# A change to a kernel

A Trainium2 kernel in raw Bass for eight cores. Each change is traced through the code before it is run; then its result is given, and at the end why.

## The inputs

From the reference program:

~~~python
D_MODEL = 1024
BATCH = 1
SEQ = 1024
DEPTH = 1
M_HEADS = 4
M_HEAD_DIM = 128
M_WIDTH = M_HEADS * M_HEAD_DIM
M_CONV = 4
M_CHUNK = 64
A_HEADS = 8
A_NOPE = 64
A_ROPE = 32
A_V = 64
A_QK = A_NOPE + A_ROPE
A_Q_RANK = 256
A_KV_RANK = 128
A_WIDTH = A_HEADS * A_V
ROPE_THETA = 10000.0
Q_BLOCK = 128
D_FF = ((8 * D_MODEL + 3 * 256 - 1) // (3 * 256)) * 256
NORM_EPS = 1e-6
IN_SIZES = (M_WIDTH, M_WIDTH, M_WIDTH, M_WIDTH, M_HEADS, M_HEADS,
            A_Q_RANK, A_KV_RANK, A_ROPE, D_MODEL, D_MODEL)
D_IN = sum(IN_SIZES)
kernel_name = "hybrid_mlstm_mla_gated_block"
_drawn_inputs = setup_inputs
def setup_inputs(seed: int = 0) -> dict:
    key = jax.random.key(seed)
    ks = jax.random.split(key, 24)
    f32 = jnp.float32
    nrm = lambda k, shape, s: jax.random.normal(k, shape, f32) * s
    gain = lambda k, shape: 1.0 + 0.02 * jax.random.normal(k, shape, f32)
    L = DEPTH
    x = jax.random.normal(ks[0], (BATCH, SEQ, D_MODEL), f32)
    c = jax.random.normal(ks[1], (BATCH, D_MODEL), f32)
    offs = jax.random.randint(ks[2], (BATCH, 1), 0, 1024, dtype=jnp.int32)
    positions = (offs + jnp.arange(SEQ, dtype=jnp.int32)[None, :]).astype(jnp.int32)
    return {
        "x": x,
        "c": c,
        "positions": positions,
        "w_ada": nrm(ks[3], (L, D_MODEL, 6 * D_MODEL), 0.5 * D_MODEL ** -0.5),
        "b_ada": nrm(ks[4], (L, 6 * D_MODEL), 0.02),
        "g_mix": gain(ks[5], (L, D_MODEL)),
        "w_in": nrm(ks[6], (L, D_MODEL, D_IN), D_MODEL ** -0.5),
        "conv_w": nrm(ks[7], (L, M_CONV, 2 * M_WIDTH), M_CONV ** -0.5),
        "conv_b": nrm(ks[8], (L, 2 * M_WIDTH), 0.02),
        "b_igate": nrm(ks[9], (L, M_HEADS), 0.1),
        "b_fgate": jnp.linspace(3.0, 6.0, M_HEADS, dtype=f32)[None, :] + nrm(ks[10], (L, M_HEADS), 0.1),
        "g_mhead": gain(ks[11], (L, M_WIDTH)),
        "g_q_lat": gain(ks[12], (L, A_Q_RANK)),
        "w_uq": nrm(ks[13], (L, A_Q_RANK, A_HEADS * A_QK), A_Q_RANK ** -0.5),
        "g_kv_lat": gain(ks[14], (L, A_KV_RANK)),
        "w_ukv": nrm(ks[15], (L, A_KV_RANK, A_HEADS * (A_NOPE + A_V)), A_KV_RANK ** -0.5),
        "w_branch_m": nrm(ks[16], (L, M_WIDTH, D_MODEL), M_WIDTH ** -0.5),
        "w_branch_a": nrm(ks[17], (L, A_WIDTH, D_MODEL), A_WIDTH ** -0.5),
        "w_out": nrm(ks[18], (L, D_MODEL, D_MODEL), D_MODEL ** -0.5),
        "g_ffn": gain(ks[19], (L, D_MODEL)),
        "w_ffn_in": nrm(ks[20], (L, D_MODEL, 2 * D_FF), D_MODEL ** -0.5),
        "w_ffn_out": nrm(ks[21], (L, D_FF, D_MODEL), D_FF ** -0.5),
        "g_final": gain(ks[22], (D_MODEL,)),
    }
def setup_inputs(seed=0):
    import zlib
    import numpy as np
    out = dict(_drawn_inputs(seed))
    spreads = {}
    factors = {'b_ada': 3.092,
     'g_mix': 8.0,
     'conv_b': 193.711,
     'b_igate': 64.0,
     'g_mhead': 30.894,
     'g_q_lat': 8.0,
     'w_uq': 3.002,
     'g_kv_lat': 8.0,
     'g_ffn': 8.0,
     'g_final': 23.348}
    for name, (base, spread) in spreads.items():
        noise = np.random.default_rng([zlib.crc32(name.encode()), seed]).standard_normal(out[name].shape)
        drawn = base * np.exp(spread * noise) if base else spread * noise
        out[name] = __import__('jax').numpy.asarray(drawn.astype(out[name].dtype))
    for name, factor in factors.items():
        out[name] = (out[name] * factor).astype(out[name].dtype)
    return out
~~~

## The kernel

This version passes the check below. Parts that the changes do not touch are left out, as marked.

~~~python
from contextlib import ExitStack
import numpy as np
import concourse.bass as bass
from concourse import mybir
F32, F32R, I32 = mybir.dt.float32, mybir.dt.float32r, mybir.dt.int32
ALU, ACT, AX = mybir.AluOpType, mybir.ActivationFunctionType, mybir.AxisListType
P = 128
BANK = 512
CORES = 8
S = 1024
D = 1024
NC = S // P
OWN = NC - 1
KT = D // P
MH, MD = 4, 128
MW = MH * MD
CONV = 4
VA = MD + 2
AH, NOPE, ROPE, AV = 8, 64, 32, 64
AQK = NOPE + ROPE
QR, KVR = 256, 128
AW = AH * AV
FF = ((8 * D + 3 * 256 - 1) // (3 * 256)) * 256
FT = FF // P
EPS = 1e-6
NEG = -1e30
HALO = P + CONV
C_K, C_V, C_O, C_I, C_F = MW, 2 * MW, 3 * MW, 4 * MW, 4 * MW + MH
C_QL = C_F + MH
C_KVL = C_QL + QR
C_KR = C_KVL + KVR
C_GATE = C_KR + ROPE
LKR, LF, LI, LW = KVR, KVR + ROPE, KVR + ROPE + MH, KVR + ROPE + 2 * MH
PW = 1024
P_KM, P_LV, P_V, P_QM, P_QL, P_OM, P_G, P_BM, P_BA, P_OUT, P_FI = 0, 4, 7, 11, 15, 17, 21, 37, 41, 45, 53
FB = FF // 256
P_FO = P_FI + 4 * FB
NPANEL = P_FO + FT
LVW, LVK, VW = LW + MD, 3, (MH - 1) * MD
RAW, XP, XRAW, SLOTS = 4, 4, 8, 4
NADA = 6 * KT
def run(first, n):
    return tuple(range(first, first + n))
def ada(first, n):
    return run(NPANEL + first, n)
LOAD_X = (*ada(0, 2), P_KM, *ada(2, 2))
LOAD_KEYS = (*ada(4, 2), P_KM + 1, *ada(6, 4), P_KM + 2, *ada(10, 2), P_KM + 3, *ada(12, 4))
XPIECES = KT // 2
PIECES = ((0, 0, 1), (1, 0, 1), (0, 1, 2), (1, 1, 2), *((k, 0, 2) for k in range(2, KT)))
POOL_LOW = tuple(n for n, (k, _, _) in enumerate(PIECES) if k in (3, 5, 7))
POOL_PANELS = run(P_KM + 1, 3)
LOAD_VALUES = (*run(P_LV, 3), *ada(16, 2), P_V, *run(P_QM, 4), *run(P_QL, 2), *ada(18, 4), P_V + 1, P_V + 2, *ada(22, 3), P_V + 3, *ada(25, 3),
               *run(P_OM, 4), *run(P_G, 4))
LOAD_GATES = (*run(P_G + 4, 4), *ada(28, 2), *run(P_G + 8, 4), *ada(30, 2))
LOAD_LAST_GATES = (*run(P_G + 12, 4), *ada(32, 2), *run(P_BM, 2))
LOAD_BRANCH = (*ada(34, 2), P_BM + 2, *ada(36, 2), P_BM + 3, *ada(38, 6), *run(P_BA, 4))
LOAD_TAIL = (*ada(44, 4), *run(P_OUT, NPANEL - P_OUT))
LOADS = ((run(0, RAW + XP), LOAD_X + LOAD_KEYS + LOAD_VALUES + LOAD_GATES), (run(0, RAW), LOAD_LAST_GATES),
         (run(0, RAW) + run(RAW + XP, XRAW), LOAD_BRANCH + LOAD_TAIL))
def places():
    where, last, turns, position = {}, {}, {}, 0
    for slots, loads in LOADS:
        for n in loads:
            slot = min(slots, key=lambda i: last[i][0] if i in last else -1)
            where[n] = (slot, turns.get(slot, 0), last[slot][1] if slot in last else None)
            last[slot] = (position, n)
            turns[slot] = turns.get(slot, 0) + 1
            position += 1
    return where
COLS = {}
# ... lines 71 to 73 left out
NCOLS = sum(n for _, n in COLS.values())
R_MH, R_BG = 0, MW
NROWS = R_BG + 2 * MH
K_ID, K_TMASK, K_TRIS, K_TRII, K_INV = 0, P, 2 * P, 3 * P, 4 * P
K_GMASK = K_INV + ROPE // 2
K_VALID, K_QVALID = K_GMASK + NC, K_GMASK + 2 * NC
NCONST = K_QVALID + HALO
VORDER = (3, 4, 5, 6, 7, 0, 1, 2)
WHERE = places()
SCALE = AQK ** -0.5
HALVES = (slice(0, BANK), slice(BANK, D))
TURN = (6.28125, 1.93500518798828125e-3, 3.0192172958656e-7)
MAGIC = 1.5 * 2.0 ** 23
# ... lines 87 to 104 left out
    def __init__(self, eng, sem, n=0):
        self.eng, self.sem, self.n = eng, sem, n
    def then(self, ins):
        ins.then_inc(self.sem, 1)
        self.n += 1
        return ins
    def wait(self):
        self.eng.wait_ge(self.sem, self.n)
def col(m, name, n=0):
    return m.cols[:, COLS[name][0] + n:COLS[name][0] + n + 1]
def kn(ap, k):
    return ap.rearrange("p (k n) -> p k n", k=k)
def bc(ap, n):
    return ap.unsqueeze(2).broadcast_to([ap.shape[0], ap.shape[1], n])
def width(n):
    return LVK * LVW if P_LV <= n < P_V else 2 * VW if P_V <= n < P_QM else PW
def raw(m, n):
    slot, w = WHERE[n][0], width(n)
    return m.raw[:, slot, 0:w] if slot < RAW else m.xp[:, slot - RAW, 0:w] if slot < RAW + XP else m.xraw[:, slot - RAW - XP, 0:w]
def landed(eng, m, n):
    slot, turn, _ = WHERE[n]
    earlier = 1 if RAW + XP <= slot < RAW + XP + 2 * XPIECES else 0
    eng.wait_ge(m.raw_landed[slot], 16 * (turn + earlier + 1))
def whole(n):
    return P_QM <= n < P_BM
def nth(n):
    return n if n < P_QM else n - (P_BM - P_QM)
def load(sp, m, n):
    slot, _, last = WHERE[n]
    if last is not None:
        if whole(last):
            sp.wait_ge(m.raw_used, last - P_QM + 1)
        elif last >= NPANEL:
            sp.wait_ge(m.ada_done, last - NPANEL + 1)
        else:
            sp.wait_ge(m.w_lo, nth(last) + 1)
    src = m.io.w_ada[n - NPANEL] if n >= NPANEL else m.io.panels[n, :, 0:width(n)]
    sp.dma_start(raw(m, n), src).then_inc(m.raw_landed[slot], 16)
def ada_dot(dve, m, i):
    w = raw(m, NPANEL + i)
    landed(dve, m, NPANEL + i)
    dve.scalar_tensor_tensor(out=w, in0=w, scalar=1.0, in1=m.csil[:, :], op0=ALU.mult, op1=ALU.mult,
                             accum_out=m.ada[:, i:i + 1]).then_inc(m.ada_done, 1)
def split_hi(act, m, n):
    landed(act, m, n)
    if nth(n) >= SLOTS:
        act.wait_ge(m.w_used, nth(n) - SLOTS + 1)
    act.activation(m.whi[:, nth(n) % SLOTS, 0:width(n)], raw(m, n), ACT.Copy).then_inc(m.w_hi, 1)
def split_lo(dve, m, n):
    dve.wait_ge(m.w_hi, nth(n) + 1)
    if nth(n) >= SLOTS:
        dve.wait_ge(m.w_used, nth(n) - SLOTS + 1)
    dve.tensor_tensor(m.wlo[:, nth(n) % SLOTS, 0:width(n)], raw(m, n), m.whi[:, nth(n) % SLOTS, 0:width(n)],
                      ALU.subtract).then_inc(m.w_lo, 1)
def panel(m, n, k):
    return kn(m.whi[:, nth(n) % SLOTS, 0:width(n)], k), kn(m.wlo[:, nth(n) % SLOTS, 0:width(n)], k)
def panel_ready(pe, m, n):
    pe.wait_ge(m.w_lo, nth(n) + 1)
def product(pe, out, lhs, rhs, start, stop):
    pe.matmul(out, lhs[0], rhs[0], start=start, stop=False)
    pe.matmul(out, lhs[0], rhs[1], start=False, stop=False)
    return pe.matmul(out, lhs[1], rhs[0], start=False, stop=stop)
def banks(m, n, w=BANK):
    return m.ps[:, n * BANK:n * BANK + w]
def whole_columns(pe, m, x, bank, n, k0, kn_, n0, start, stop):
    landed(pe, m, n)
    w = kn(raw(m, n), kn_)
    for k in range(kn_):
        mm = pe.matmul(banks(m, bank, n0), x[:, k0 + k, :], w[:, k, :], start=start and k == 0, stop=stop and k == kn_ - 1)
    mm.then_inc(m.raw_used, 1)
def stage_project(nc, m, io):
    with ExitStack() as ctx:
        alloc = lambda name, shape, dt=F32: ctx.enter_context(nc.sbuf_tensor(name, shape, dt))
        sem = lambda name: nc.alloc_semaphore(name)
# ... lines 179 to 189 left out
        sq = alloc("sq", [P, 2, QR])
        squares = temp.rearrange("p s (k n) -> p s k n", k=2)
        rot = m.gos[:, :].rearrange("p (a t n) -> p a t n", a=4, t=NC)
        u_late = m.u_late
# ... lines 194 to 198 left out
        c_landed = sem("c_landed")
        c_sig, c_sil, c_spread, c_ready = sem("c_sig"), sem("c_sil"), sem("c_spread"), sem("c_ready")
        sq_act, sq_dve, sq_used = (sem(n) for n in ("sq_act", "sq_dve", "sq_used"))
        ms_ready, rms_ready, rms_spread, rms_wide = (sem(n) for n in ("ms_ready", "rms_ready", "rms_spread", "rms_wide"))
        ready = sem("pool_ready")
        x_scaled, u_ready, u_wide, ulo_ready, ulo_pool = (sem(n) for n in ("x_scaled", "u_ready", "u_wide", "ulo_ready", "ulo_pool"))
# ... lines 205 to 212 left out
        def tokens(n):
            return slice(PIECES[n][1] * BANK, PIECES[n][2] * BANK)
        def low_ready(eng, n):
            mine = sum(i in POOL_LOW for i in range(n + 1))
            if n in POOL_LOW:
                eng.wait_ge(ulo_pool, mine)
            else:
                eng.wait_ge(ulo_ready, n + 1 - mine)
        def low_all_ready(eng):
            eng.wait_ge(ulo_ready, len(PIECES) - len(POOL_LOW))
            eng.wait_ge(ulo_pool, len(POOL_LOW))
        def on_sync(sp):
            sp.dma_start(csil[0:1, :], io.c).then_inc(c_landed, 16)
            def half_of_x(half):
                for j in range(XPIECES):
                    sp.dma_start(xs[:, 2 * j:2 * j + 2, half * BANK:(half + 1) * BANK], io.xt[half, j]).then_inc(x_landed[half * XPIECES + j], 16)
            half_of_x(0)
            sp.dma_start(m.ident, io.const[:, K_ID:K_ID + P]).then_inc(const_landed, 16)
            sp.dma_start(m.cols[:, :], io.cols).then_inc(cols_landed, 16)
            for n in LOAD_X:
                load(sp, m, n)
            half_of_x(1)
            for n in LOAD_KEYS:
                load(sp, m, n)
                if n == P_KM + 2:
                    sp.dma_start(m.const[:, P:NCONST], io.const[:, P:NCONST]).then_inc(const_landed, 16)
                    sp.dma_start(pos_i[:, :], io.positions).then_inc(pos_landed, 16)
            sp.dma_start(m.rows[:, :], io.rows.partition_broadcast(P)).then_inc(rows_landed, 16)
            for n in LOAD_VALUES:
                load(sp, m, n)
        def on_pool(pool):
            own = Count(pool, m.pool_own)
            pool.memset(m.ones[:, :], 1.0).then_inc(ready, 1)
            pool.memset(m.neghalf[:, :], -0.5).then_inc(ready, 1)
            for s in range(2):
                pool.memset(conv[:, s, 0:CONV], 0.0).then_inc(ready, 1)
            for half in range(2):
                pool.wait_ge(ms_ready, 4 * half + 4)
                pool.tensor_tensor(m.stat[:, NC + 4 * half:NC + 4 * half + 4], m.stat[:, 4 * half:4 * half + 4], m.neghalf[:, 0:4], ALU.pow).then_inc(rms_ready, 1)
            def u_low(n):
                k, c = PIECES[n][0], tokens(n)
                pool.wait_ge(u_wide, sum(i in POOL_LOW for i in range(n + 1)))
                pool.tensor_tensor(ulo[:, k, c], xs[:, k, c], uhi[:, k, c], ALU.subtract).then_inc(ulo_pool, 1)
            for n, i in enumerate(POOL_LOW):
                split_lo(pool, m, POOL_PANELS[n])
                u_low(i)
            pool.wait_ge(u_ready, len(PIECES))
            low_all_ready(pool)
            pool.memset(m.vaug[:, :, :, MD:VA], 1.0).then_inc(ready, 1)
            pool.tensor_tensor(u_late, uhi[:, :, S - HALO:S], ulo[:, :, S - HALO:S], ALU.add).then_inc(late_ready, 1)
            step = lambda ins: (own.then(ins), own.wait())
            inv = m.const[:, K_INV:K_INV + ROPE // 2].unsqueeze(1).broadcast_to([P, NC, ROPE // 2])
            part_of_turns = rot[:, 0:2, :, :].rearrange("p a t n -> p a (t n)")
            pool.wait_ge(pos_ready, 1)
            pool.wait_ge(const_landed, 32)
            for half in range(2):
                step(pool.tensor_tensor(kn(ang[:, half, :], NC), bc(pos[:, :], ROPE // 2), inv, ALU.mult))
# ... lines 270 to 277 left out
            pool.tensor_scalar(ang[:, :, :], ang[:, :, :], 3.1415925, -3.1415925, ALU.min, ALU.max).then_inc(ang_ready, 1)
            s = m.stat[:, 2 * NC:3 * NC]
            pool.wait_ge(lat_sq, NC)
            step(pool.tensor_scalar(s, s, 1.0 / KVR, EPS, ALU.mult, ALU.add))
            pool.tensor_tensor(m.stat[:, 3 * NC:4 * NC], s, m.neghalf[:, 0:NC], ALU.pow).then_inc(lat_rms, 1)
            s = m.stat[:, 4 * NC:4 * NC + 1]
            pool.wait_ge(ql_sq, 1)
            step(pool.tensor_scalar(s, s, 1.0 / QR, EPS, ALU.mult, ALU.add))
            pool.tensor_tensor(m.stat[:, 4 * NC + 1:4 * NC + 2], s, m.neghalf[:, 0:1], ALU.pow).then_inc(ql_rms, 1)
            m.pool_steps = own.n
        def on_act(act):
            own = Count(act, m.act_own)
            act.wait_ge(c_landed, 16)
            act.activation(crow, csil[0:1, :], ACT.Sigmoid).then_inc(c_sig, 1)
            def spread(half):
                act.wait_ge(rms_spread, half + 1)
                act.activation(rms[:, half * BANK:(half + 1) * BANK], banks(m, 1 + 2 * half), ACT.Copy).then_inc(rms_wide, 1)
            def high_part(n):
                k, c = PIECES[n][0], tokens(n)
                act.wait_ge(x_scaled, n + 1)
                act.activation(uhi[:, k, c], xs[:, k, c], ACT.Identity, bias=aff[:, KT + k:KT + k + 1]).then_inc(u_ready, 1)
                if n in POOL_LOW:
                    act.activation(xs[:, k, c], xs[:, k, c], ACT.Identity, bias=aff[:, KT + k:KT + k + 1]).then_inc(u_wide, 1)
            for i in range(2 * XPIECES):
                half, j = divmod(i, XPIECES)
                act.wait_ge(x_landed[i], 16)
                if i >= 2:
                    act.wait_ge(sq_used, i - 1)
                n = 1 if half == 0 else 2
                act.activation(squares[:, i % 2, 0:n, :], xs[:, 2 * j:2 * j + n, half * BANK:(half + 1) * BANK], ACT.Square).then_inc(sq_act, 1)
                if i == 1:
                    act.wait_ge(c_spread, 1)
                    for half, c in enumerate(HALVES):
                        act.activation(csil[:, c], banks(m, 4 + 2 * half), ACT.Copy).then_inc(c_ready, 1)
                if i == XPIECES - 1:
                    split_hi(act, m, P_KM)
                    spread(0)
                    high_part(0)
                    high_part(1)
            spread(1)
            for n in range(2, len(PIECES)):
                high_part(n)
                k = PIECES[n][0]
                if n >= 3 and k in (1, 3, 5):
                    split_hi(act, m, P_KM + (k + 1) // 2)
                if k == 6:
                    act.wait_ge(pos_landed, 16)
                    act.activation(pos[:, :], pos_i[:, :], ACT.Copy).then_inc(pos_ready, 1)
            def keys_in(t):
                act.wait_ge(*((km_done, t + 1) if t < 3 else (m.w_used, P_KM + 4)))
                if t >= 2:
                    act.wait_ge(conv_acc, t - 1)
                else:
                    act.wait_ge(ready, 4)
                    act.wait_ge(sq_used, 2 * XPIECES)
                act.activation(temp[:, t % 2, :], banks(m, 2 * t, S), ACT.Copy).then_inc(km_copied, 1)
            def conv_first(t):
                act.wait_ge(km_drained, t + 1)
                act.activation(m.kt[:, t, :], conv[:, t % 2, 1:1 + S], ACT.Identity, scale=col(m, "conv_w", MH + t), bias=col(m, "conv_b", MH + t)).then_inc(conv_tap, 1)
            def conv_silu(t):
                act.wait_ge(conv_acc, t + 1)
                act.activation(m.kt[:, t, :], m.kt[:, t, :], ACT.Silu).then_inc(m.kt_ready, 1)
            def latent(t):
                if t == 0:
                    act.wait_ge(ready, 5)
                act.wait_ge(*((lat_done, t + 1) if t < 7 else (m.w_used, P_V)))
                act.activation(m.lat[:, t, :], banks(m, t, LW), ACT.Copy).then_inc(lat_drained, 1)
                act.activation(m.vaug[:, t, 0, 0:MD], banks(m, t)[:, LW:LVW], ACT.Copy).then_inc(v0_drained, 1)
            def values(i):
                t = VORDER[i]
                act.wait_ge(*((v_done, i + 1) if i < 7 else (m.w_used, P_V + 4)))
                act.activation(m.vaug[:, t, 1:MH, 0:MD], kn(banks(m, t, VW), MH - 1), ACT.Copy).then_inc(m.v_drained, 1)
            def high(first, n):
                for p in range(first, first + n):
                    split_hi(act, m, p)
            high(P_LV, 3)
            keys_in(0)
# ... lines 355 to 370 left out
            for t in range(NC):
                if t >= 2:
                    act.wait_ge(lat_sq, t - 1)
                act.activation(sq[:, t % 2, 0:KVR], m.lat[:, t, 0:KVR], ACT.Square, accum_out=m.stat[:, 2 * NC + t:2 * NC + t + 1]).then_inc(lat_sq, 1)
            conv_silu(3)
            act.wait_ge(late_ready, 1)
# ... lines 377 to 380 left out
            act.wait_ge(lat_sq, NC)
            act.activation(sq[:, 0, :], m.qlat[:, :], ACT.Square, accum_out=m.stat[:, 4 * NC:4 * NC + 1]).then_inc(ql_sq, 1)
            act.wait_ge(g_ready, 1)
            own.then(act.activation(gt[:, :, :], gx[:, :, :], ACT.Abs))
# ... lines 385 to 390 left out
            for t in range(NC):
                act.activation(m.ckv[:, t, :], m.ckv[:, t, :], ACT.Copy, scale=m.stat[:, 3 * NC + t:3 * NC + t + 1]).then_inc(m.ckv_ready, 1)
            act.wait_ge(ang_ready, 1)
            act.activation(m.cs[:, :, :], ang[:, :, :], ACT.Sin).then_inc(sin_ready, 1)
            high(P_V + 2, 1)
            act.wait_ge(ql_rms, 1)
            act.activation(m.qlat[:, :], m.qlat[:, :], ACT.Copy, scale=m.stat[:, 4 * NC + 1:4 * NC + 2]).then_inc(m.qlat_ready, 1)
            high(P_V + 3, 1)
            act.wait_ge(conv_acc, 5)
# ... lines 400 to 402 left out
        def on_dve(dve):
            own = Count(dve, m.dve_own, m.dve_steps)
            def step(ins):
                own.then(ins)
                own.wait()
            dve.wait_ge(c_sig, 1)
            dve.tensor_tensor(crow, crow, csil[0:1, :], ALU.mult).then_inc(c_sil, 1)
            def dots(first, n):
                for i in range(first, first + n):
                    ada_dot(dve, m, i)
            def affine(k):
                dve.wait_ge(m.ada_done, 2 * k + 2)
                dve.tensor_tensor(aff[:, KT + k:KT + k + 1], m.ada[:, 2 * k:2 * k + 1], col(m, "b_sh1", k), ALU.add).then_inc(aff_ready, 1)
                dve.scalar_tensor_tensor(out=aff[:, k:k + 1], in0=m.ada[:, 2 * k + 1:2 * k + 2], scalar=col(m, "b_sc1", k), in1=col(m, "g_mix", k),
                                         op0=ALU.add, op1=ALU.mult).then_inc(aff_ready, 1)
            def scaled(n):
                k, c = PIECES[n][0], tokens(n)
                dve.wait_ge(rms_wide, PIECES[n][2])
                dve.wait_ge(aff_ready, 2 * k + 2)
                for j in range(PIECES[n][1], PIECES[n][2]):
                    dve.wait_ge(x_landed[j * XPIECES + k // 2], 16)
                dve.scalar_tensor_tensor(out=xs[:, k, c], in0=xs[:, k, c], scalar=aff[:, k:k + 1], in1=rms[:, c], op0=ALU.mult, op1=ALU.mult).then_inc(x_scaled, 1)
            def u_low(n):
                k, c = PIECES[n][0], tokens(n)
                dve.wait_ge(u_ready, n + 1)
                dve.scalar_tensor_tensor(out=ulo[:, k, c], in0=xs[:, k, c], scalar=aff[:, KT + k:KT + k + 1], in1=uhi[:, k, c],
                                         op0=ALU.add, op1=ALU.subtract).then_inc(ulo_ready, 1)
            def low(first, n):
                for p in range(first, first + n):
                    split_lo(dve, m, p)
            def mean_square(half):
                dve.wait_ge(sq_used, XPIECES * (half + 1))
                for t in range(4):
                    dve.tensor_scalar(m.stat[:, 4 * half + t:4 * half + t + 1], banks(m, 2 * t + 1)[:, half:half + 1], 1.0 / D, EPS, ALU.mult, ALU.add).then_inc(ms_ready, 1)
            for j in range(XPIECES):
                dve.wait_ge(x_landed[j], 16)
                if j >= 2:
                    dve.wait_ge(sq_used, j - 1)
                x = xs[:, 2 * j + 1, 0:BANK]
                dve.tensor_tensor(squares[:, j % 2, 1, :], x, x, ALU.mult).then_inc(sq_dve, 1)
            dve.wait_ge(cols_landed, 16)
            c = COLS["b_sc1"][0]
            dve.tensor_scalar(m.cols[:, c:c + 2 * KT], m.cols[:, c:c + 2 * KT], 1.0, None, ALU.add).then_inc(b_ready, 1)
            dve.wait_ge(c_ready, 2)
            dve.wait_ge(b_ready, 1)
            mean_square(0)
            dots(0, 2)
            affine(0)
            scaled(0)
            low(P_KM, 1)
            u_low(0)
            dots(2, 2)
            affine(1)
            scaled(1)
            u_low(1)
            mean_square(1)
            scaled(2)
            scaled(3)
            u_low(2)
            for n in range(4, len(PIECES)):
                k = PIECES[n][0]
                dots(2 * k, 2)
                affine(k)
                scaled(n)
                if n - 1 not in POOL_LOW:
                    u_low(n - 1)
            if len(PIECES) - 1 not in POOL_LOW:
                u_low(len(PIECES) - 1)
            def keys_in(t):
                dve.wait_ge(km_copied, t + 1)
                dve.wait_ge(const_landed, 32)
                last = kn(temp[:, t % 2, :], NC)[:, :, P - CONV + 1:P]
                dve.tensor_tensor(last, last, bc(m.const[:, K_VALID:K_VALID + NC], CONV - 1), ALU.mult).then_inc(km_drained, 1)
            def taps(t, out, src, width, first):
                for j in range(1, CONV):
                    w = col(m, "conv_w", j * 2 * MH + t)
                    ins = dve.scalar_tensor_tensor(out=out, in0=src[:, first + j:first + j + width], scalar=w, in1=out, op0=ALU.mult, op1=ALU.add)
                    if j < CONV - 1:
                        step(ins)
                return ins
            def keys_conv(t):
                dve.wait_ge(conv_tap, t + 1)
                dve.wait_ge(km_drained, t + 1)
                taps(MH + t, m.kt[:, t, :], conv[:, t % 2, :], S, 1).then_inc(conv_acc, 1)
            dve.wait_ge(ready, 4)
            dve.wait_ge(m.w_lo, P_LV)
            low(P_LV, 3)
            dots(16, 2)
            keys_in(0)
            keys_in(1)
# ... lines 493 to 498 left out
            keys_conv(3)
            dots(18, 2)
            dve.wait_ge(lat_drained, NC)
            dve.wait_ge(rows_landed, 16)
# ... lines 503 to 526 left out
            dve.sem_inc(m.lf_ready, 1)
            dots(20, 2)
            low(P_V + 1, 1)
            dve.wait_ge(sin_ready, 1)
# ... lines 531 to 537 left out
            dve.tensor_tensor(m.kr[:, :, ROPE // 2:ROPE], rot[:, 2, :, :], rot[:, 3, :, :], ALU.add).then_inc(m.kr_ready, 1)
            dots(22, 2)
            low(P_V + 2, 1)
            dots(24, 1)
            low(P_V + 3, 1)
            dots(25, 3)
            m.dve_steps = own.n
        def on_pe(pe):
            pe.wait_ge(ready, 4)
            pe.wait_ge(c_sil, 1)
            for half, c in enumerate(HALVES):
                mm = pe.matmul(banks(m, 4 + 2 * half), m.ones[0:1, :], crow[:, c], start=True, stop=True)
            mm.then_inc(c_spread, 1)
            def sum_squares(i):
                half, j = divmod(i, XPIECES)
                if i == 0:
                    pe.wait_ge(ready, 1)
                pe.wait_ge(sq_act, i + 1)
                if half == 0:
                    pe.wait_ge(sq_dve, j + 1)
                for k in range(2):
                    for t in range(4):
                        mm = pe.matmul(banks(m, 2 * t + 1)[:, half:half + 1], squares[:, i % 2, k, t * P:(t + 1) * P], m.ones[:, 0:1],
                                       start=j + k == 0, stop=j == XPIECES - 1 and k == 1)
                mm.then_inc(sq_used, 1)
            def spread(half):
                pe.wait_ge(const_landed, 16)
                pe.wait_ge(rms_ready, half + 1)
                for t in range(4):
                    mm = pe.matmul(banks(m, 1 + 2 * half)[:, t * P:(t + 1) * P], m.stat[:, NC + 4 * half + t:NC + 4 * half + t + 1].broadcast_to([P, P]), m.ident,
                                   start=True, stop=True)
                mm.then_inc(rms_spread, 1)
            u = lambda k, c0, w: (uhi[:, k, c0:c0 + w], ulo[:, k, c0:c0 + w])
            def keys(t, half, k):
                w = [x[:, k % 2, t * P:(t + 1) * P] for x in panel(m, P_KM + k // 2, 2)]
                return product(pe, banks(m, 2 * t + half), w, u(k, half * BANK, BANK), k == 0, k == KT - 1)
            for i in range(XPIECES):
                sum_squares(i)
            spread(0)
            for n, (k, first, last) in enumerate(PIECES):
                if n == 0:
                    panel_ready(pe, m, P_KM)
                    pe.wait_ge(c_ready, 2)
                elif k % 2 == 0 and k:
                    panel_ready(pe, m, P_KM + k // 2)
                if n == 1:
                    sum_squares(XPIECES)
                elif n == 2:
                    for i in range(XPIECES + 1, 2 * XPIECES):
                        sum_squares(i)
                    spread(1)
                    pe.wait_ge(rms_wide, 2)
                low_ready(pe, n)
                for t in range(4):
                    for half in range(first, last):
                        mm = keys(t, half, k)
                    if k == KT - 1 and t < 3:
                        mm.then_inc(km_done, 1)
                if k % 2 and last == 2:
                    mm.then_inc(m.w_used, 1)
            for g in range(2):
                for j in range(3):
                    if g == 0:
                        panel_ready(pe, m, P_LV + j)
                    w = panel(m, P_LV + j, LVK)
                    ks = range(LVK * j, min(LVK * (j + 1), KT))
                    for t in range(4 * g, 4 * g + 4):
                        if j == 0 and t % 2 == 0:
                            pe.wait_ge(km_drained, t // 2 + 1)
                        for k in ks:
                            mm = product(pe, banks(m, t, LVW), u(k, t * P, P), [x[:, k % LVK, :] for x in w], k == 0, k == KT - 1)
                        if j == 2 and t < NC - 1:
                            mm.then_inc(lat_done, 1)
                    if g:
                        mm.then_inc(m.w_used, 1)
            pe.wait_ge(late_ready, 1)
            for first in range(2):
                for j in range(4):
                    landed(pe, m, P_QM + j)
                    w = kn(raw(m, P_QM + j), 2)
                    for t in (first, first + 2):
                        if j == 0 and first == 0:
                            pe.wait_ge(v0_drained, t // 2 + 1)
                        for k in range(2):
                            mm = pe.matmul(banks(m, t // 2)[:, t % 2 * HALO:(t % 2 + 1) * HALO], w[:, k, t * P:(t + 1) * P], u_late[:, 2 * j + k, :],
                                           start=j + k == 0, stop=j == 3 and k == 1)
                    if first:
                        mm.then_inc(m.raw_used, 1)
# ... lines 626 to 640 left out
def stage_mix(nc, m, io):
    with ExitStack() as ctx:
        alloc = lambda name, shape, dt=F32: ctx.enter_context(nc.sbuf_tensor(name, shape, dt))
        sem = lambda name: nc.alloc_semaphore(name)
# ... lines 645 to 647 left out
        KH, KL, QL, ONE = 0, 2 * ROPE, ROPE, 3 * ROPE
# ... lines 649 to 679 left out
        def on_sync(sp):
            sp.wait_ge(m.w_used, P_QM)
            sp.dma_start(wuq[:, :, :], io.w_uq.rearrange("(k p) n -> p k n", p=P)).then_inc(w_landed, 16)
            sp.dma_start(wukt[:, :, :], io.w_ukt).then_inc(w_landed, 16)
            sp.dma_start(wuv[:, :, :], io.w_uv).then_inc(w_landed, 16)
            sp.dma_start(kmask, io.kmask).then_inc(w_landed, 16)
            for n in LOAD_GATES + LOAD_LAST_GATES:
                load(sp, m, n)
            sp.wait_ge(num_done, 1)
            for n in LOAD_BRANCH:
                load(sp, m, n)
        def on_pool(pool):
            pool.wait_ge(m.z_drained, 2)
            pool.wait_ge(m.rows_landed, 16)
            pool.tensor_tensor(m.gos[:, :], m.gos[:, :], m.rows[:, R_MH:R_MH + MW], ALU.mult).then_inc(gos_ready, 1)
            for t in range(NC):
                pool.wait_ge(st_ready, t + 1)
                pool.wait_ge(d_ready, t + 1)
                pool.tensor_tensor(st[:, t, :], st[:, t, :], dd[:, t % 4, :], ALU.mult).then_inc(sw_ready, 1)
            pool.wait_ge(var_ready, 1)
            pool.tensor_tensor(var[:, :], var[:, :], m.neghalf[:, 0:MH], ALU.pow).then_inc(rms_ready, 1)
        def on_act(act):
# ... lines 702 to 705 left out
            act.activation(eye[:, :], m.ident, ACT.Copy)
            act.activation(qr[ONE:ONE + 1, :, :], m.ones[ONE:ONE + 1, :].unsqueeze(1).broadcast_to([1, AH, P]), ACT.Copy).then_inc(mask_ready, 1)
            for half in range(2):
                act.wait_ge(ckvt_done, half + 1)
# ... lines 710 to 713 left out
            def scores_t(t):
                act.wait_ge(st_done, t + 1)
                act.activation(st[:, t, :], banks(m, 3), ACT.Copy, scale=MD ** -0.5).then_inc(st_ready, 1)
            def gate(i):
                act.wait_ge(m.raw_used, P_G + 4 * i + 4 - P_QM)
                act.activation(m.gsig[:, i * BANK:(i + 1) * BANK], banks(m, 1), ACT.Copy).then_inc(g_drained, 1)
            def decays(t):
                act.wait_ge(*((rb_ready, 1) if t < OWN else (rbm_ready, 1)))
                src = rb if t < OWN else rbm
                if t >= 4:
                    act.wait_ge(sw_ready, t - 3)
                for h in range(MH):
                    ins = act.activation(dd[:, t % 4, h * P:(h + 1) * P], src[:, h * P:(h + 1) * P], ACT.Exp, bias=a_[:, t, h:h + 1])
                ins.then_inc(d_ready, 1)
# ... lines 728 to 762 left out
            def turned(h):
                act.wait_ge(t_done, 2 * h + 1)
                if h >= 4:
                    act.wait_ge(pv_done, h // 2 - 1)
                act.activation(pt[:, 0:4, (h % 4) * P:(h % 4 + 1) * P], kn(banks(m, 4), 4), ACT.Copy).then_inc(t_act, 1)
            def latent_out(g):
                act.wait_ge(pv_done, g + 1)
                act.activation(olat[:, g, :], banks(m, 6, 2 * P), ACT.Copy, scale=col(m, "g_kv")).then_inc(olat_ready, 1)
# ... lines 771 to 793 left out
        def on_dve(dve):
            own = Count(dve, m.dve_own, m.dve_steps)
            def step(ins):
                own.then(ins)
                own.wait()
            def dots(first, n):
                for i in range(first, first + n):
                    ada_dot(dve, m, i)
# ... lines 802 to 848 left out
            def maxima(h):
                dve.wait_ge(sc_done, h + 1)
                step(dve.tensor_reduce(mx[:, h:h + 1], banks(m, 2 * (h % 2), S), AX.X, ALU.max))
                dve.tensor_scalar(nb[:, h:h + 1], mx[:, h:h + 1], -SCALE, None, ALU.mult).then_inc(nb_ready, 1)
            def turned(h):
                dve.wait_ge(t_done, 2 * h + 2)
                if h >= 4:
                    dve.wait_ge(pv_done, h // 2 - 1)
                dve.tensor_copy(pt[:, 4:8, (h % 4) * P:(h % 4 + 1) * P], kn(banks(m, 5), 4)).then_inc(t_dve, 1)
# ... lines 858 to 862 left out
            for h in range(AH):
# ... lines 864 to 878 left out
                if h == 5:
                    dve.wait_ge(ss_ready, MH)
                    step(dve.tensor_tensor(var[:, :], ss[:, :], den[:, :], ALU.mult))
                    dve.tensor_scalar(var[:, :], var[:, :], 1.0 / MD, EPS, ALU.mult, ALU.add).then_inc(var_ready, 1)
                    dve.wait_ge(rms_ready, 1)
                    dve.wait_ge(gos_ready, 1)
# ... lines 885 to 916 left out
            def gates(i, js):
                if js[0] == 0:
                    pe.wait_ge(*((g_drained, i) if i else (m.v_drained, 7)))
                    pe.wait_ge(m.own_ready, 1)
                for j in js:
                    whole_columns(pe, m, m.uown, 1, P_G + 4 * i + j, 2 * j, 2, BANK, j == 0, j == 3)
            def scores_t(t):
                if t == 0:
                    pe.wait_ge(m.z_drained, 2)
                    pe.wait_ge(m.qt_ready, 1)
                    pe.wait_ge(m.kt_ready, MH)
                else:
                    pe.wait_ge(st_ready, t)
                for h in range(MH):
                    mm = pe.matmul(banks(m, 3)[:, h * P:(h + 1) * P], m.kt[:, h, t * P:(t + 1) * P], m.qt[:, h, :], start=True, stop=True)
                mm.then_inc(st_done, 1)
# ... lines 933 to 1001 left out
            def turn(h):
                pe.wait_ge(e_ready, h + 1)
                if h == 0:
                    pe.wait_ge(num_ready, 2)
                for half in range(2):
                    if h:
                        pe.wait_ge(*((t_act, h) if half == 0 else (t_dve, h)))
                    for t in range(4 * half, 4 * half + 4):
                        mm = pe.transpose(banks(m, 4 + half)[:, (t % 4) * P:(t % 4 + 1) * P], prob[:, h % 2, t * P:(t + 1) * P], m.ident)
                    mm.then_inc(t_done, 1)
            def latent_out(g):
                pe.wait_ge(t_act, 2 * g + 2)
                pe.wait_ge(t_dve, 2 * g + 2)
                pe.wait_ge(*((olat_ready, g) if g else (qabs_split, 2)))
                for t in range(NC):
                    mm = pe.matmul(banks(m, 6, 2 * P), m.ckv[:, t, :], pt[:, t, (g % 2) * 2 * P:(g % 2 + 1) * 2 * P], start=t == 0, stop=t == NC - 1)
                mm.then_inc(pv_done, 1)
            def heads_out(g):
                pe.wait_ge(olat_ready, g + 1)
                for i in range(2):
                    h = 2 * g + i
                    mm = pe.matmul(banks(m, 7)[:, h * AV:(h + 1) * AV], olat[:, g, i * P:(i + 1) * P], wuv[:, h, :], start=True, stop=True)
                if g == AH // 2 - 1:
                    mm.then_inc(o_done, 1)
            def numerators():
                pe.wait_ge(sw_ready, NC)
                pe.wait_ge(m.v_drained, NC)
                for h in range(MH):
                    for t in range(NC):
                        mm = pe.matmul(banks(m, 4 + h // 2)[:, (h % 2) * 256:(h % 2) * 256 + VA], st[:, t, h * P:(h + 1) * P], m.vaug[:, t, h, :], start=t == 0, stop=t == NC - 1)
                mm.then_inc(num_done, 1)
# ... lines 1033 to 1046 left out
def stage_tail(nc, m, io):
    with ExitStack() as ctx:
        alloc = lambda name, shape, dt=F32: ctx.enter_context(nc.sbuf_tensor(name, shape, dt))
        sem = lambda name: nc.alloc_semaphore(name)
# ... lines 1051 to 1059 left out
        squares, var = alloc("squares", [P, D]), alloc("tail_var", [P, 2, 4])
# ... lines 1061 to 1070 left out
        def _(sp):
            for n in LOAD_TAIL:
                load(sp, m, n)
                if n == P_OUT + 4:
                    sp.dma_start(xown[:, :], io.x_own).then_inc(x_landed, 16)
                if n == P_FI + 4:
                    sp.dma_start(final[:, :], io.g_final.partition_broadcast(P)).then_inc(tail_landed, 16)
            for half, c in enumerate(HALVES):
                sp.wait_ge(out_ready, half + 1)
                sp.dma_start(io.out[:, c], hn[:, c]).then_inc(out_stored, 16)
            sp.wait_ge(out_stored, 32)
        @block.gpsimd
        def _(pool):
            for i in range(2):
                pool.wait_ge(var_ready, i + 1)
                pool.tensor_tensor(var[:, i, 3:4], var[:, i, 2:3], m.neghalf[:, 0:1], ALU.pow).then_inc(rms_ready, 1)
        @block.scalar
        def _(act):
# ... lines 1089 to 1091 left out
            def gate(i, g):
                act.wait_ge(gt_done, i + 1)
                act.activation(g[:, :], banks(m, 6, D), ACT.Copy).then_inc(gt_ready, 1)
# ... lines 1095 to 1103 left out
            for n in range(P_OUT + 4, P_FI + 4):
                split_hi(act, m, n)
                if n == P_OUT + 5:
                    gate(1, gt2)
            def sum_squares(i):
                for half, c in enumerate(HALVES):
                    act.wait_ge(h_ready, 2 * i + half + 1)
                    act.activation(squares[:, c], h[:, c], ACT.Square, accum_out=var[:, i, half:half + 1]).then_inc(sq_done, 1)
            sum_squares(0)
            for k in range(KT):
                act.wait_ge(u_ready, k + 1)
                act.activation(uhi[:, k, :], u2[:, k, :], ACT.Copy).then_inc(u_hi, 1)
            def hidden_hi(i):
                act.wait_ge(hid_turned, i + 1)
                act.activation(hhi[:, 2 * i:2 * i + 2, :], kn(banks(m, i % 2, 256), 2), ACT.Copy).then_inc(hid_hi, 1)
# ... lines 1119 to 1132 left out
        def _(dve):
            own = Count(dve, m.dve_own, m.dve_steps)
            def step(ins):
                own.then(ins)
                own.wait()
# ... lines 1138 to 1167 left out
            def residual(i, g, base):
                dve.wait_ge(gt_ready, i + 1)
                for half, c in enumerate(HALVES):
                    dve.wait_ge(*((m.w_used, nth((P_FI, NPANEL)[i])) if half else (half_done, i + 1)))
                    step(dve.tensor_tensor(ya[:, c], banks(m, 2, D)[:, c], g[:, c], ALU.mult))
                    dve.tensor_tensor(h[:, c], ya[:, c], base[:, c], ALU.add).then_inc(h_ready, 1)
                if i == 0:
                    split_lo(dve, m, P_FI + 1)
                dve.wait_ge(sq_done, 2 * i + 2)
                step(dve.tensor_tensor(var[:, i, 2:3], var[:, i, 0:1], var[:, i, 1:2], ALU.add))
                dve.tensor_scalar(var[:, i, 2:3], var[:, i, 2:3], 1.0 / D, EPS, ALU.mult, ALU.add).then_inc(var_ready, 1)
                dve.wait_ge(rms_ready, i + 1)
            dve.wait_ge(x_landed, 16)
            residual(0, gt1, xown[:, :])
            for c in HALVES:
                dve.tensor_scalar(hn[:, c], h[:, c], var[:, 0, 3:4], None, ALU.mult).then_inc(hn_ready, 1)
            def u_low(k):
                dve.wait_ge(u_hi, k + 1)
                dve.tensor_tensor(ulo[:, k, :], u2[:, k, :], uhi[:, k, :], ALU.subtract).then_inc(u_lo, 1)
# ... lines 1187 to 1196 left out
            def hidden_lo(i):
                dve.wait_ge(hid_hi, i + 1)
                dve.tensor_tensor(hlo[:, 2 * i:2 * i + 2, :], kn(banks(m, i % 2, 256), 2), hhi[:, 2 * i:2 * i + 2, :], ALU.subtract).then_inc(hid_lo, 1)
# ... lines 1200 to 1222 left out
            def gate(i):
                for k in range(KT):
                    mm = pe.matmul(banks(m, 6, D)[:, k * P:(k + 1) * P], m.gcol[:, i * KT + k:i * KT + k + 1].broadcast_to([P, P]), m.ident, start=True, stop=True)
                mm.then_inc(gt_done, 1)
            def half_panel(n, half, bank, x, k, start, stop):
                panel_ready(pe, m, n)
                return product(pe, banks(m, bank + half), [y[:, k, :] for y in x], [y[:, 0, half * BANK:(half + 1) * BANK] for y in panel(m, n, 1)], start, stop)
            def rows_panel(n, bank, x, k, start, stop):
                for half in range(2):
                    mm = half_panel(n, half, bank, x, k, start, stop)
                mm.then_inc(m.w_used, 1)
            def last_panels(first, x, blocks):
                for half in range(2):
                    for n in (blocks - 2, blocks - 1):
                        mm = half_panel(first + n, half, 2, x, n, False, n == blocks - 1)
                        if half:
                            mm.then_inc(m.w_used, 1)
                    if half == 0:
                        mm.then_inc(half_done, 1)
# ... lines 1242 to 1270 left out
            def turn_hidden(i):
                pe.wait_ge(hid_ready, i + 1)
                if i >= 2:
                    pe.wait_ge(hid_lo, i - 1)
                for k in range(2):
                    mm = pe.transpose(banks(m, i % 2)[:, k * P:(k + 1) * P], hid[:, i % 2, k * P:(k + 1) * P], m.ident)
                mm.then_inc(hid_turned, 1)
# ... lines 1278 to 1303 left out
def overlay(nc, *tensors):
    with ExitStack() as over:
        return [over.enter_context(nc.sbuf_tensor(*t)) for t in tensors]
def program(nc, io):
    with ExitStack() as ctx:
        m = Record()
        m.io = io
        alloc = lambda name, shape, dt=F32: ctx.enter_context(nc.sbuf_tensor(name, shape, dt))
        sem = lambda name: nc.alloc_semaphore(name)
# ... lines 1313 to 1315 left out
        m.w_hi, m.w_lo, m.w_used, m.raw_used, m.ada_done = (sem(n) for n in ("w_hi", "w_lo", "w_used", "raw_used", "ada_done"))
        m.const, m.cols, m.ones = alloc("const", [P, NCONST]), alloc("cols", [P, NCOLS]), alloc("ones", [P, P])
        m.ident = m.const[:, K_ID:K_ID + P]
        m.stat, m.neghalf = alloc("stat", [P, 5 * NC]), alloc("neghalf", [P, NC])
# ... lines 1320 to 1331 left out
        m.ps = ctx.enter_context(nc.psum_tensor("ps", [P, 8 * BANK], F32))
        with ExitStack() as mid:
            tmp = lambda name, shape, dt=F32: mid.enter_context(nc.sbuf_tensor(name, shape, dt))
# ... lines 1335 to 1348 left out
            m.xraw = ctx.enter_context(nc.sbuf_tensor("xraw", [P, XRAW, PW], F32, side="right"))
# ... lines 1350 to 1352 left out
            def _(sp):
                project[0](sp)
                mix[0](sp)
            @block.gpsimd
            def _(pool):
                project[1](pool)
                mix[1](pool)
            @block.scalar
            def _(act):
                project[2](act)
                mix[2](act)
            @block.vector
            def _(dve):
                project[3](dve)
                mix[3](dve)
            @block.tensor
            def _(pe):
                project[4](pe)
                mix[4](pe)
        stage_tail(nc, m, io)
def weight_panels(w_in, w_branch_m, w_branch_a, w_out, w_ffn_in, w_ffn_out):
    def blocks(w, k, n):
        return list(w.reshape(-1, k, P, n).transpose(0, 2, 1, 3).reshape(-1, P, k * n))
# ... lines 1376 to 1388 left out
def ada_pieces(w):
    first = [np.stack([w[:, n * D:(n + 1) * D] for n in (a, a + 1)], axis=1).reshape(D, 2, KT, P).transpose(2, 1, 3, 0) for a in (0, 3)]
    rest = [w[:, a * D:(a + 1) * D].T.reshape(KT, P, D) for a in (2, 5)]
    return np.concatenate([x.reshape(-1, P, D) for x in first + rest])
def build(nc, args, out):
    io = Record()
    io.panels, io.w_ada, io.c, io.cols, io.rows, io.g_final = (args[n] for n in ("panels", "w_ada", "c", "cols", "rows", "g_final"))
    io.w_uq, io.w_ukt, io.w_uv = (args[n] for n in ("w_uq", "w_ukt", "w_uv"))
    io.xt, io.x_own, io.positions, io.const, io.kmask = (args[n] for n in ("xt", "x_own", "positions", "const", "kmask"))
    io.out = out
    program(nc, io)
def kernel(**inputs):
# ... lines 1401 to 1423 left out
    args = {name: nc.dram_tensor(f"in_{name}", v.shape, mybir.dt.from_np(v.dtype), kind="ExternalInput").ap() for name, v in maps[0].items()}
    out = nc.dram_tensor("out_rows", (P, D), F32, kind="ExternalOutput").ap()
# ... lines 1426 to 1429 left out
~~~

## The check

Each version is built for the chip and then run in the instruction-level simulator with its race detector on. The run must end, and the outputs must be finite and agree with the reference within bounds. A version can fail by a data race, a semaphore race, a deadlock, NaN or inf, wrong values, a read of memory that it has not written, or a refusal by the build. The simulator fills memory that was never written with NaN and refuses most reads of bytes that still belong to an earlier tile.

## Change 1, to the kernel above

~~~diff
--- before.py
+++ after.py
@@ -46,7 +46,7 @@
 LOAD_X = (*ada(0, 2), P_KM, *ada(2, 2))
 LOAD_KEYS = (*ada(4, 2), P_KM + 1, *ada(6, 4), P_KM + 2, *ada(10, 2), P_KM + 3, *ada(12, 4))
 XPIECES = KT // 2
-PIECES = ((0, 0, 1), (1, 0, 1), (0, 1, 2), (1, 1, 2), *((k, 0, 2) for k in range(2, KT)))
+PIECES = tuple((k, 0, 2) for k in range(KT))
 POOL_LOW = tuple(n for n, (k, _, _) in enumerate(PIECES) if k in (3, 5, 7))
 POOL_PANELS = run(P_KM + 1, 3)
 LOAD_VALUES = (*run(P_LV, 3), *ada(16, 2), P_V, *run(P_QM, 4), *run(P_QL, 2), *ada(18, 4), P_V + 1, P_V + 2, *ada(22, 3), P_V + 3, *ada(25, 3),
@@ -229,9 +229,9 @@
             half_of_x(0)
             sp.dma_start(m.ident, io.const[:, K_ID:K_ID + P]).then_inc(const_landed, 16)
             sp.dma_start(m.cols[:, :], io.cols).then_inc(cols_landed, 16)
+            half_of_x(1)
             for n in LOAD_X:
                 load(sp, m, n)
-            half_of_x(1)
             for n in LOAD_KEYS:
                 load(sp, m, n)
                 if n == P_KM + 2:
@@ -254,6 +254,7 @@
                 pool.wait_ge(u_wide, sum(i in POOL_LOW for i in range(n + 1)))
                 pool.tensor_tensor(ulo[:, k, c], xs[:, k, c], uhi[:, k, c], ALU.subtract).then_inc(ulo_pool, 1)
             for n, i in enumerate(POOL_LOW):
+                pool.wait_ge(m.w_lo, POOL_PANELS[n])
                 split_lo(pool, m, POOL_PANELS[n])
                 u_low(i)
             pool.wait_ge(u_ready, len(PIECES))
@@ -309,17 +310,15 @@
                     act.wait_ge(c_spread, 1)
                     for half, c in enumerate(HALVES):
                         act.activation(csil[:, c], banks(m, 4 + 2 * half), ACT.Copy).then_inc(c_ready, 1)
-                if i == XPIECES - 1:
-                    split_hi(act, m, P_KM)
+                if i == XPIECES + 1:
                     spread(0)
-                    high_part(0)
-                    high_part(1)
+            split_hi(act, m, P_KM)
             spread(1)
-            for n in range(2, len(PIECES)):
+            for n in range(len(PIECES)):
                 high_part(n)
                 k = PIECES[n][0]
-                if n >= 3 and k in (1, 3, 5):
-                    split_hi(act, m, P_KM + (k + 1) // 2)
+                if k in (0, 2, 4):
+                    split_hi(act, m, P_KM + 1 + k // 2)
                 if k == 6:
                     act.wait_ge(pos_landed, 16)
                     act.activation(pos[:, :], pos_i[:, :], ACT.Copy).then_inc(pos_ready, 1)
@@ -433,7 +432,7 @@
             def mean_square(half):
                 dve.wait_ge(sq_used, XPIECES * (half + 1))
                 for t in range(4):
-                    dve.tensor_scalar(m.stat[:, 4 * half + t:4 * half + t + 1], banks(m, 2 * t + 1)[:, half:half + 1], 1.0 / D, EPS, ALU.mult, ALU.add).then_inc(ms_ready, 1)
+                    dve.tensor_scalar(m.stat[:, 4 * half + t:4 * half + t + 1], banks(m, 2 * t + 1 - half)[:, 0:1], 1.0 / D, EPS, ALU.mult, ALU.add).then_inc(ms_ready, 1)
             for j in range(XPIECES):
                 dve.wait_ge(x_landed[j], 16)
                 if j >= 2:
@@ -446,23 +445,14 @@
             dve.wait_ge(c_ready, 2)
             dve.wait_ge(b_ready, 1)
             mean_square(0)
+            mean_square(1)
             dots(0, 2)
             affine(0)
             scaled(0)
             low(P_KM, 1)
-            u_low(0)
-            dots(2, 2)
-            affine(1)
-            scaled(1)
-            u_low(1)
-            mean_square(1)
-            scaled(2)
-            scaled(3)
-            u_low(2)
-            for n in range(4, len(PIECES)):
-                k = PIECES[n][0]
-                dots(2 * k, 2)
-                affine(k)
+            for n in range(1, len(PIECES)):
+                dots(2 * n, 2)
+                affine(n)
                 scaled(n)
                 if n - 1 not in POOL_LOW:
                     u_low(n - 1)
@@ -557,7 +547,7 @@
                     pe.wait_ge(sq_dve, j + 1)
                 for k in range(2):
                     for t in range(4):
-                        mm = pe.matmul(banks(m, 2 * t + 1)[:, half:half + 1], squares[:, i % 2, k, t * P:(t + 1) * P], m.ones[:, 0:1],
+                        mm = pe.matmul(banks(m, 2 * t + 1 - half)[:, 0:1], squares[:, i % 2, k, t * P:(t + 1) * P], m.ones[:, 0:1],
                                        start=j + k == 0, stop=j == XPIECES - 1 and k == 1)
                 mm.then_inc(sq_used, 1)
             def spread(half):
@@ -571,22 +561,19 @@
             def keys(t, half, k):
                 w = [x[:, k % 2, t * P:(t + 1) * P] for x in panel(m, P_KM + k // 2, 2)]
                 return product(pe, banks(m, 2 * t + half), w, u(k, half * BANK, BANK), k == 0, k == KT - 1)
-            for i in range(XPIECES):
+            for i in range(2 * XPIECES):
+                if i == XPIECES:
+                    pe.wait_ge(c_ready, 2)
                 sum_squares(i)
-            spread(0)
+                if i == XPIECES:
+                    spread(0)
+            spread(1)
             for n, (k, first, last) in enumerate(PIECES):
                 if n == 0:
-                    panel_ready(pe, m, P_KM)
                     pe.wait_ge(c_ready, 2)
-                elif k % 2 == 0 and k:
+                    pe.wait_ge(rms_wide, 2)
+                if k % 2 == 0:
                     panel_ready(pe, m, P_KM + k // 2)
-                if n == 1:
-                    sum_squares(XPIECES)
-                elif n == 2:
-                    for i in range(XPIECES + 1, 2 * XPIECES):
-                        sum_squares(i)
-                    spread(1)
-                    pe.wait_ge(rms_wide, 2)
                 low_ready(pe, n)
                 for t in range(4):
                     for half in range(first, last):
~~~

### Trace

1. The hunks in order.
 - `PIECES` becomes eight entries `(k, 0, 2)`, so `POOL_LOW` becomes (3, 5, 7).
 - On SP, `half_of_x(1)` moves ahead of `LOAD_X`.
 - Pool gains `wait_ge(m.w_lo, POOL_PANELS[n])` before `split_lo`.
 - On ACT, `spread(0)` moves to i == 5. `split_hi(P_KM)` follows the loop, `high_part` runs for n = 0..7, and panels 1, 2, 3 are split after k = 0, 2, 4.
 - On DVE, `mean_square` reads `banks(2t+1-half)[:, 0:1]`. Both halves run before the dots, and pieces 1..7 share one loop.
 - On PE, `sum_squares` writes the same new banks. All eight run first, with `spread(0)` after i = 4 and `spread(1)` at the end. The key loop waits on `c_ready`, `rms_wide` 2 and the panels.

2. Counts from `PIECES`. ACT gives 8 `u_ready`. DVE `u_low` runs for n−1 = 0, 1, 2, 4, 6, which is five `ulo_ready`; 7 is in `POOL_LOW`, so the trailing call is skipped. Pool gives three `ulo_pool`. `low_all_ready` asks for 8−3 = 5 and 3. In `low_ready`, n = 0 asks `ulo_ready` 1, n = 3 asks `ulo_pool` 1, n = 4 asks 5−1 = 4 (pieces 0, 1, 2, 4), n = 6 asks 5, and n = 7 asks `ulo_pool` 3. Each count names the right piece.

3. PE output counts. `if k % 2 and last == 2` fires at k = 1, 3, 5, 7, so `w_used` reaches 4, as the ACT wait `(m.w_used, P_KM + 4)` needs. `km_done` is raised at k = 7 for t = 0, 1, 2, on the last half's matmul, matching `t < 3`. For every bank 2t+half, start falls at k = 0 and stop at k = 7, so the eight groups sit in eight banks.

4. Banks of the sums. Half 0 uses 1, 3, 5, 7; half 1 uses 0, 2, 4, 6. The `csil` spread holds banks 4 and 6, which ACT copies at i == 1. Could `sum_squares(4)` write bank 4 during that copy? PE has `if i == XPIECES: pe.wait_ge(c_ready, 2)` directly before it, and 2 comes after both copies. No overlap.

5. DVE reads 1, 3, 5, 7 in `mean_square(0)` while PE may run `sum_squares(4)` in 0, 2, 4, 6: different banks. `spread(0)` on PE writes bank 1 only after `rms_ready` 1, which Pool gives after `ms_ready` 4, when all four reads are done. ACT then reads bank 1 while PE continues in 0, 2, 4, 6. `mean_square(1)` waits for `sq_used` 8, and PE's next write is bank 3, behind `rms_ready` 2 (thus `ms_ready` 8). That wait also clears bank 3 of half 0's sums. The key matmuls, which overwrite all banks, wait for `rms_wide` 2, after both ACT reads. The ordering closes bank by bank.

6. Accumulation flags. Is a half 1 group cleared midway? The group in bank 0 starts at i = 4 and ends at i = 7. The intervening `spread(0)` writes bank 1, and per the Trainium skill's PSUM page a `first_mm` clears bits only in its own 2 KiB bank. Half 0's groups stop at i = 3 before bank 1 is reused. Within `spread`, four starts in one bank clear bits but keep data, and nothing accumulates there. Sums stay whole.

7. `squares` slots. ACT at i = 4 writes both parts of slot 0 after `sq_used` ≥ 3, i.e. after `sum_squares(2)`; i = 5 waits 4, i = 7 waits 6. DVE writes part 1 only for j = 0..3, and `sum_squares(4)` onward does not wait on `sq_dve`, since ACT has n = 2 there. Layout is unaffected by the bank move.

8. Circular waits around `spread(0)`. ACT issues Square 5 (needs `sq_used` 4), then waits `rms_spread` 1. PE needs `sq_act` 5 for `sum_squares(4)`, already issued, then `rms_ready` 1. That needs DVE past `c_ready` 2, `b_ready` and `sq_used` 4, none of which depends on ACT beyond i = 4. Afterwards ACT reads bank 1, PE does i = 5 with `sq_act` 6, ACT's i = 6 needs `sq_used` 5 and i = 7 needs 6. DVE sits at `sq_used` 8 and is not needed by this chain. No cycle.

9. Slots from `places()`: ada0, ada1, panel 0, ada2, ada3, ada4, ada5, panel 1 take slots 0..7 with no wait. Then ada6 waits `ada_done` 1, ada7 2, ada8 (slot 2) `w_lo` 1, ada9 `ada_done` 3, panel 2 (slot 4) 4, ada10 5, ada11 6, panel 3 (slot 7) `w_lo` 2, ada12 `ada_done` 7, up to ada15 at 10. `half_of_x(1)` waits for nothing and goes to separate columns of `xs`.

10. Does the new order starve a load? `split_hi(P_KM)` and, after piece 0, panel 1 need loads without waits. DVE's `low(P_KM, 1)` then gives `w_lo` 1. ACT after piece 2 needs panel 2: `ada_done` 4 is reached by `dots(2, 2)` before `scaled(1)`. ACT after piece 4 needs panel 3: `ada_done` 6 (before `scaled(2)`) and `w_lo` 2 from Pool, whose `split_lo(1)` needs `w_hi` 2, given after piece 0. Pool then waits at `u_low(3)` for ACT's piece 3, which comes before ACT's wait for panel 3. DVE's `dots(12, 2)` needs SP past panel 3, the same condition. All live.

11. `w_lo` has two incrementing engines. With ACT splitting panel 1 early, could Pool's increment arrive before DVE's for panel 0 and satisfy `panel_ready(P_KM)` or ada8's load? Pool's first added wait is `w_lo` ≥ 1, and only DVE can supply that. Pool then waits 2 and 3, its own increments, and DVE returns with `wait_ge(m.w_lo, P_LV)` = 4. Counts identify panels.

12. `xs` being overwritten by `scaled(0)` across both halves: is ACT's Square of half 1 finished? DVE passed `sq_used` 8, whose matmuls waited `sq_act` 8; `rms_wide` 2 covers both halves of `rms`. `x_landed[k//2]` and `x_landed[4 + k//2]` are waited too.

13. Removed waits: DVE `rms_wide` 1 became 2 (stronger). PE's `const_landed` 16 for the identity still precedes `spread`. The second constant DMA comes after panel 2's load, thus after `ada_done` 4, which follows `scaled(0)` and `rms_wide` 2; so it cannot mix with that wait. `pos_landed` at k = 6 follows the panel 2 load, which needs nothing later.

14. Pool's `vaug` memset and `u_late` follow `u_ready` 8 and `low_all_ready`, so the last `xs` and `rms` readers are done. Lines 179–189, 194–198 and 205–212 (allocations and aliases) are left out. No new buffer is added, and operand shapes stay [P, 1] PSUM columns and a 1024-wide SBUF row, both legal.

15. Weighing: no fault is found. The riskiest new access is `sum_squares(4)` writing banks 4 and 6, closed by `pe.wait_ge(c_ready, 2)`. Next is the early panel 1 low split, closed by Pool's new `w_lo` wait. The version is expected to run to the end with unchanged values.

Verdict before the run: it passes the check (chance of passing: 92 in 100).

### Result

The version passed the check. It also gave the right result on a Trainium2 chip.

## Why change 1 passed

A near version failed with a semaphore race:

~~~text
SemaphoreRace: Pool (I-244) increments semaphore 117:w_lo from 1 to 2 and is not ordered after SP (I-75)'s wait for it >= 1, which can be met by DVE (I-732) (incremented it to 1) and also by this update: on hardware the wait may pass after either.
~~~

From that version to this one:

~~~diff
--- before.py
+++ after.py
@@ -255,4 +255,5 @@
                 pool.tensor_tensor(ulo[:, k, c], xs[:, k, c], uhi[:, k, c], ALU.subtract).then_inc(ulo_pool, 1)
             for n, i in enumerate(POOL_LOW):
+                pool.wait_ge(m.w_lo, POOL_PANELS[n])
                 split_lo(pool, m, POOL_PANELS[n])
                 u_low(i)
~~~

The place most open to breakage is `w_lo`, one counter raised by both DVE and Pool. Change 1 moves ACT's `split_hi` of panel 1 to just after `high_part(0)`, which needs only `x_scaled` 1. DVE issues `scaled(0)` before `low(P_KM, 1)`. So `w_hi` can reach 2, and Pool's `split_lo` of panel 1 can run, with nothing ordering it after DVE's panel 0 increment.

SP's load of ada piece 8 into slot 2, last held by panel 0, waits for `w_lo` >= 1. The message reports that wait: DVE (I-732) can meet it, and so can Pool (I-244), which raises the count from 1 to 2. The near version differs only in lacking `pool.wait_ge(m.w_lo, POOL_PANELS[n])`. With it, Pool waits for 1, which only DVE can supply, then for 2 and 3.

The message and code give the rule: an increment by another engine that could meet a wait must be ordered after that wait, or after the increment that the wait is meant for. The kernel before the change had no such line. There the split of panel 1 followed `high_part(3)`, hence `x_scaled` 4, and DVE issued `scaled(3)` after `low(P_KM, 1)`.

Without the line, SP could likely overwrite panel 0 while DVE still reads it, and `panel_ready` on PE could pass early. No chip run of the near version is shown.

The trace in hindsight. The forecast was right. Step 11 decided it: it asks whether Pool's increment could arrive before DVE's for panel 0, names ada piece 8's load, and closes it with Pool's wait for 1, the very line the near version lacks. Step 9's slots recount correctly: piece 8 is the sixth load after the five of `LOAD_X` and comes before panel 2, in slot 2, behind `w_lo` 1. Step 2's five `ulo_ready` and three `ulo_pool` also recount. Step 14 names left-out allocation lines and guesses nothing from them. The result settles the bank moves of steps 4 to 6 and the wait chains of steps 8 and 10, in the simulator and in the chip run.

To carry over. When a change issues a producer earlier and two engines increment one semaphore, check for each wait on a low count that the second engine's increment is ordered after that wait or after the first engine's increment, by a wait and not by the usual timing.
